# A change to a kernel

A Trainium2 kernel in Tile. Each change is traced through the code before it is run; then its result is given, and at the end why.

## The inputs

From the reference program:

~~~python
D_MODEL = 1024
BATCH = 1
SEQ = 1024
DEPTH = 1
MEM_LEN = 256
M_HEADS = 4
M_DQK = 128
M_DV = 256
CHUNK = 128
CONV_K = 4
D_HEADS = 8
D_HD = 64
D_DV = 2 * D_HD
Q_BLOCK = 128
C_HEADS = 4
C_DQK = 128
C_DV = 256
D_FF = 4 * D_MODEL
N_BRANCH = 3
EPS = 1e-6
M_QK_W = M_HEADS * M_DQK
M_V_W = M_HEADS * M_DV
D_Q_W = D_HEADS * 2 * D_HD
D_V_W = D_HEADS * D_DV
C_Q_W = C_HEADS * C_DQK
C_V_W = C_HEADS * C_DV
IN_SPLIT_SIZES = (M_QK_W, M_QK_W, M_V_W, M_HEADS, M_HEADS, M_V_W, D_Q_W, D_Q_W, D_V_W, C_Q_W)
IN_COLS = sum(IN_SPLIT_SIZES)
kernel_name = 'hybrid_mlstm_diffattn_memxattn_block'
_drawn_inputs = setup_inputs
def setup_inputs(seed: int = 0) -> dict:
    key = jax.random.key(seed)
    ks = iter(jax.random.split(key, 40))
    def nrm(shape, scale):
        return scale * jax.random.normal(next(ks), shape, jnp.float32)
    def gain(shape):
        return 1.0 + nrm(shape, 0.02)
    L = DEPTH
    return {
        'x': nrm((BATCH, SEQ, D_MODEL), 1.0),
        'mem': nrm((BATCH, MEM_LEN, D_MODEL), 1.0),
        'norm_mix_g': gain((L, D_MODEL)),
        'w_in': nrm((L, D_MODEL, IN_COLS), D_MODEL ** -0.5),
        'b_igate': nrm((L, M_HEADS), 0.1),
        'b_fgate': jnp.linspace(3.0, 6.0, M_HEADS, dtype=jnp.float32)[None, :] + nrm((L, M_HEADS), 0.1),
        'conv_w': nrm((L, CONV_K, 2 * M_QK_W), CONV_K ** -0.5),
        'conv_b': nrm((L, 2 * M_QK_W), 0.02),
        'm_norm_g': gain((L, M_V_W)),
        'dq_norm_g': gain((L, D_HD)),
        'dk_norm_g': gain((L, D_HD)),
        'lam_q1': nrm((L, D_HD), 0.1),
        'lam_k1': nrm((L, D_HD), 0.1),
        'lam_q2': nrm((L, D_HD), 0.1),
        'lam_k2': nrm((L, D_HD), 0.1),
        'subln_g': gain((L, D_DV)),
        'cq_norm_g': gain((L, C_DQK)),
        'ck_norm_g': gain((L, C_DQK)),
        'mem_norm_g': gain((L, D_MODEL)),
        'w_mem_kv': nrm((L, D_MODEL, C_Q_W + C_V_W), D_MODEL ** -0.5),
        'w_gate': nrm((L, D_MODEL, N_BRANCH * D_MODEL), D_MODEL ** -0.5),
        'b_gate': nrm((L, N_BRANCH * D_MODEL), 0.02),
        'w_proj_m': nrm((L, M_V_W, D_MODEL), M_V_W ** -0.5),
        'w_proj_d': nrm((L, D_V_W, D_MODEL), D_V_W ** -0.5),
        'w_proj_c': nrm((L, C_V_W, D_MODEL), C_V_W ** -0.5),
        'w_out': nrm((L, D_MODEL, D_MODEL), D_MODEL ** -0.5),
        'norm_mlp_g': gain((L, D_MODEL)),
        'w_up': nrm((L, D_MODEL, D_FF), D_MODEL ** -0.5),
        'w_down': nrm((L, D_FF, D_MODEL), D_FF ** -0.5),
    }
def setup_inputs(seed=0):
    import zlib
    import numpy as np
    out = dict(_drawn_inputs(seed))
    spreads = {}
    factors = {'norm_mix_g': 2.979,
     'b_igate': 64.0,
     'conv_b': 61.391,
     'm_norm_g': 46.861,
     'dq_norm_g': 6.212,
     'dk_norm_g': 6.11,
     'lam_k2': 3.673,
     'subln_g': 34.201,
     'cq_norm_g': 8.0,
     'ck_norm_g': 8.0,
     'mem_norm_g': 8.0,
     'b_gate': 8.0,
     'norm_mlp_g': 8.98}
    for name, (base, spread) in spreads.items():
        noise = np.random.default_rng([zlib.crc32(name.encode()), seed]).standard_normal(out[name].shape)
        drawn = base * np.exp(spread * noise) if base else spread * noise
        out[name] = __import__('jax').numpy.asarray(drawn.astype(out[name].dtype))
    for name, factor in factors.items():
        out[name] = (out[name] * factor).astype(out[name].dtype)
    return out
~~~

## The kernel

This version passes the check below. Parts that the changes do not touch are left out, as marked.

~~~python
import math
from contextlib import ExitStack, contextmanager
import numpy as np
import concourse.bass as bass
import concourse.tile as tile
from concourse import mybir
from concourse.masks import make_identity
F32 = mybir.dt.float32
F32R = mybir.dt.float32r
AF = mybir.ActivationFunctionType
ALU = mybir.AluOpType
AX = mybir.AxisListType
PSUM = bass.MemoryType.PSUM
P = 128
D = 1024
S = 1024
NT = 8
NK = 8
EPS = 1e-6
# ... lines 20 to 28 left out
    def tile(self, shape, dt, tag, name):
        return self.pools[int(tag[-1])].tile(shape, dt, tag=tag, name=name)
# ... lines 31 to 33 left out
    def tile(self, *a, **k):
        self.i += 1
        return self.pools[self.i % len(self.pools)].tile(*a, **k)
# ... lines 37 to 44 left out
class Layer:
    def __init__(self, tc, a, out):
        self.tc, self.nc, self.a, self.out = tc, tc.nc, a, out
        self.V, self.A = tc.nc.vector, tc.nc.scalar
        self.n = 0
    def name(self, s):
        self.n += 1
        return f"{s}_{self.n}"
# ... lines 53 to 72 left out
    def split(self, hi, lo, src, scale=None):
# ... lines 74 to 77 left out
        else:
            nc.scalar.activation(hi, src, AF.Copy, scale=scale)
            nc.vector.scalar_tensor_tensor(out=lo, in0=src, scalar=scale, in1=f32(hi), op0=ALU.mult, op1=ALU.subtract)
# ... lines 81 to 91 left out
    def rsqrt_mean(self, r, ss, width, n):
        g = self.nc.gpsimd
        g.tensor_scalar(r, ss, 1.0 / width, EPS, op0=ALU.mult, op1=ALU.add)
        g.tensor_tensor(out=r, in0=r, in1=self.mhalf[:, 0:n], op=ALU.pow)
# ... lines 96 to 137 left out
    def consts(self, tmp):
# ... lines 139 to 141 left out
        self.mhalf = cp.tile([P, 32], F32, name="mhalf")
        nc.gpsimd.memset(self.mhalf, -0.5)
# ... lines 144 to 159 left out
        nc.vector.scalar_tensor_tensor(
            out=d[:, 33:34], in0=v[:, R_CQ : R_CQ + 1], scalar=128.0**-0.5, in1=v[:, R_CK : R_CK + 1],
            op0=ALU.mult, op1=ALU.mult,
        )
        self.gc = d[:, 33:34]
        nc.vector.scalar_tensor_tensor(
            out=d[:, 34:35], in0=v[:, R_DQ : R_DQ + 1], scalar=64.0**-0.5, in1=v[:, R_DK : R_DK + 1],
            op0=ALU.mult, op1=ALU.mult,
# ... lines 168 to 180 left out
    def norm_rows(self, src, r1, scr):
        nc = self.nc
        nc.scalar.activation(scr, src, AF.Square, accum_out=r1)
        self.rsqrt_mean(r1, r1, D, 1)
        nc.vector.tensor_scalar_mul(src, src, r1)
    def mem_kv(self, pool, tmp, xs):
# ... lines 187 to 201 left out
        self.mv = pool.tile([P, 2, 2, D], F32R, name="mv")
# ... lines 203 to 210 left out
        for t in range(2):
# ... lines 212 to 214 left out
            scr = tmp.tile([P, D], F32, tag="sq", name=self.name("scr"))
# ... lines 216 to 218 left out
            self.rsqrt_mean(r4, r4, 128, 4)
            for h in range(4):
                nc.vector.tensor_scalar_mul(kr[:, h * P : (h + 1) * P], kr[:, h * P : (h + 1) * P], r4[:, h : h + 1])
            pt = self.tp_tile()
            for h in range(4):
                nc.tensor.transpose(pt[:, h * P : (h + 1) * P], kr[:, h * P : (h + 1) * P], self.ident)
            p4 = pt.rearrange("p (h t) -> p h t", h=4)
# ... lines 226 to 233 left out
    def phase_x(self, kv, tmp):
        nc, a = self.nc, self.a
        def load(src, tag):
            x = tmp.tile([P, D], F32, tag=tag, name=self.name(tag))
            nc.sync.dma_start(x, src)
            return x
        def norm(x):
            r = tmp.tile([P, 1], F32, tag="r1", name=self.name("r1"))
            scr = tmp.tile([P, D], F32, tag="sq", name=self.name("scr"))
# ... lines 243 to 248 left out
        xs = [load(a["x"][t * P : (t + 1) * P, :], "xk") for t in range(NT)]
# ... lines 250 to 267 left out
    def branch_c(self, pool):
        nc, a = self.nc, self.a
        V = nc.vector
# ... lines 271 to 273 left out
        def stream():
            for t in range(NT):
# ... lines 276 to 287 left out
                self.rsqrt_mean(r4, r4, 128, 4)
# ... lines 289 to 293 left out
        def turn(t):
            pt = self.tp_tile()
            for h in range(4):
                self.transpose(pt[:, h * P : (h + 1) * P], Q[t][0][:, h * P : (h + 1) * P])
            qT = pool.tile([P, 2, 512], F32R, tag="cqT", name=self.name("cqT"))
            self.split(qT[:, 0], qT[:, 1], pt, self.gc)
            Q[t].append(qT)
        def scores(t):
# ... lines 302 to 310 left out
            V.scalar_tensor_tensor(out=mx[:, 4:8], in0=mx[:, 0:4], scalar=-1.0, in1=r4, op0=ALU.mult, op1=ALU.mult)
            pe = pool.tile([P, D], F32, tag="cpe", name=self.name("cpe"))
# ... lines 313 to 323 left out
        def ptr(hf, h, j):
            pt = self.tp_tile()
            for i in range(4):
                c = h * 256 + j * P
                self.transpose(pt[:, i * P : (i + 1) * P], pr[hf * 4 + i][:, c : c + P])
            t = pool.tile([P, 2, 512], F32R, tag="cpT", name=self.name("cpT"))
            self.split(t[:, 0], t[:, 1], pt)
# ... lines 331 to 346 left out
        add = lambda p, f, *x: items.append((p, lambda: f(*x)))
        for t in range(NT):
# ... lines 349 to 413 left out
    def m_gates(self, pool, gi, gf):
        nc = self.nc
        V = nc.vector
# ... lines 417 to 431 left out
        V.tensor_scalar(s, w, 1.0 / 15, 1.0 / 13, op0=ALU.mult, op1=ALU.add)
# ... lines 433 to 435 left out
        V.scalar_tensor_tensor(out=s, in0=s, scalar=2.0, in1=u, op0=ALU.mult, op1=ALU.mult)
        V.scalar_tensor_tensor(out=s, in0=f_, scalar=0.0, in1=s, op0=ALU.min, op1=ALU.subtract)
        V.memset(z, 0.0)
        V.tensor_tensor_scan(b, s, z, 0.0, op0=ALU.add, op1=ALU.add)
        V.tensor_sub(aa, i_, b)
        V.tensor_tensor_scan(ca, aa, aa, NEG, op0=ALU.max, op1=ALU.max)
# ... lines 442 to 484 left out
    def branch_m(self, pool, gp, tail):
        nc, a = self.nc, self.a
        V, G = nc.vector, nc.gpsimd
# ... lines 488 to 497 left out
        wqk, wv, wo = ({} for _ in range(3))
# ... lines 499 to 539 left out
        def conv(hd, hf, j, ps):
# ... lines 541 to 551 left out
            V.tensor_scalar(
                c, x[:, 3:515], cw(3), self.vec[:, R_CB + ft : R_CB + ft + 1], op0=ALU.mult, op1=ALU.add
            )
            for q in range(3):
                V.scalar_tensor_tensor(out=c, in0=x[:, q : q + 512], scalar=cw(q), in1=c, op0=ALU.mult, op1=ALU.add)
            th = pool.tile([P, 512], F32, tag="cth", name=self.name("cth"))
            nc.scalar.activation(th, c, AF.Tanh, scale=0.5)
            V.scalar_tensor_tensor(out=c, in0=th, scalar=1.0, in1=c, op0=ALU.add, op1=ALU.mult)
# ... lines 560 to 578 left out
        def krows(hd, hf):
            h = H[hd, hf]
            k_ = h["cv"][1]
            pt = self.tp_tile()
            for i in range(4):
                self.transpose(pt[:, i * P : (i + 1) * P], k_[:, i * P : (i + 1) * P])
            ks = pool.tile([P, 2, 512], F32R, tag="ks", name=self.name("ks"))
            for i in range(4):
                s = slice(i * P, (i + 1) * P)
                r = W + hf * 16 + hd + i * 4
                self.split(ks[:, 0, s], ks[:, 1, s], pt[:, s], self.gcol[:, r : r + 1])
# ... lines 590 to 606 left out
        def scores(hd, hf):
            h = H[hd, hf]
            qh, kh, ngb = h[0], h[1], h["ngb"]
            st = self.tp_tile()
            for i in range(4):
                s = slice(i * P, (i + 1) * P)
                self.mm3(st[:, s], (kh[:, 0, s], kh[:, 1, s]), (qh[:, 0, s], qh[:, 1, s]), True, True)
            V.tensor_mul(ngb, ngb, st)
# ... lines 615 to 617 left out
        def chunk(hd, hf, i):
# ... lines 619 to 629 left out
            C, Ch = H.get("C"), H.get("Ch")
            if t < NT - 1:
# ... lines 632 to 635 left out
            if t < NT - 1:
# ... lines 637 to 639 left out
                else:
                    V.scalar_tensor_tensor(
                        out=Cn, in0=C, scalar=self.decay[:, r : r + 1], in1=up, op0=ALU.mult, op1=ALU.add
# ... lines 643 to 653 left out
            if i == 3:
                self.rsqrt_mean(ss[:, 4:8], ss[:, 0:4], 256, 4)
        def final(hd, hf, m):
# ... lines 657 to 664 left out
            pt = self.tp_tile()
            for i in range(4):
                self.transpose(pt[:, i * P : (i + 1) * P], hS[:, i, m * P : (m + 1) * P])
            V.scalar_tensor_tensor(out=tho, in0=tho, scalar=1.0, in1=pt, op0=ALU.add, op1=ALU.mult)
# ... lines 669 to 677 left out
        def stream():
            for t in range(NT):
# ... lines 680 to 701 left out
        add = lambda p, f, *x: items.append((p, lambda: f(*x)))
# ... lines 703 to 723 left out
        for n in range(8):
# ... lines 725 to 727 left out
            kt, st, ch, fi = (9, 2, 14, 34) if n == 0 else (-2, 2, 7, 33) if n == 1 else (-16, -8, 3, 29)
            if n >= 1:
                add(e + kt - 6, inter, hd, hf)
                add(e + st - 4, decays, hd, hf)
            else:
                add(e + 9, inter, hd, hf)
                add(e + 9, decays, hd, hf)
                st = 10
            add(e + kt, krows, hd, hf)
            add(e + st, scores, hd, hf)
# ... lines 738 to 764 left out
    def d_gemm(self, pool, kv):
        nc = self.nc
        V, A = self.V, self.A
        self.after, self.prep = [], []
        def turns(raws, rr, vh):
# ... lines 770 to 772 left out
            def turn(c):
                pt = self.other_tile()
                for i in range(4):
                    self.transpose(pt[:, i * P : (i + 1) * P], raws[i][:, c].rearrange("p a d -> p (a d)"))
                return pt
            def q_(c):
                lo = slice(64 - c * 64, 128 - c * 64)
                pt = turn(c)
                A.activation(qT[:, c], pt, AF.Copy, scale=self.gd)
                V.scalar_tensor_tensor(
                    out=qT[lo, c], in0=pt[lo], scalar=self.gd[lo], in1=f32(qT[lo, c]), op0=ALU.mult, op1=ALU.subtract
# ... lines 784 to 788 left out
            def k_(c):
                pt = turn(2 + c)
                A.copy(kd[:, c], pt)
                V.tensor_sub(kl[:, c], pt, f32(kd[:, c]))
# ... lines 793 to 795 left out
            return [(lambda: q_(0), none), (lambda: q_(1), scale), (lambda: k_(0), none), (lambda: k_(1), none)]
        def evict(ps, i, raws, vh, rr):
# ... lines 798 to 805 left out
            def rest():
                V.tensor_reduce(rr[:, i], scr.rearrange("p (a d) -> p a d", a=4), axis=AX.X, op=ALU.add)
                if i == 3:
                    rl = rr.rearrange("p a b -> p (a b)")
                    self.rsqrt_mean(rl, rl, 64, 16)
# ... lines 811 to 826 left out
    def branch_d(self, pool, dw):
        nc = self.nc
        self.pinned = True
        V, A = self.V, self.A = InOrder(self.tc, nc.vector), InOrder(self.tc, nc.scalar)
# ... lines 831 to 841 left out
        def ahead(tile):
            for _ in range((1, 1, 1, 1, 1, 1, 0, 2)[tile % 8]):
# ... lines 844 to 846 left out
                elif len(self.dw.get(7, ())) == NK:
# ... lines 848 to 852 left out
        def scores(s, c):
# ... lines 854 to 857 left out
            if c == 0:
                info[s] = [
                    [pool.tile([P, D], F32, tag=f"dpe{q}", name=self.name("dpe")) for q in range(2)],
# ... lines 861 to 864 left out
            q_ = qT[:, c, i * P : (i + 1) * P]
            for h2 in range(hf + 1):
                w_ = 512 if h2 < hf else (i + 1) * P
                o = sc[:, h2 * 512 : h2 * 512 + w_]
                self.mm(o, q_, kv[hd * 2 + h2][1][:, c, 0:w_], start=True, stop=False)
                self.mm(o, q_, kv[hd * 2 + h2][2][:, c, 0:w_], start=False, stop=True)
            V.tensor_tensor_reduce(
                out=sc[:, 0:n], in0=sc[:, 0:n], in1=self.tmask[:, D - n : D], scale=1.0, scalar=-3.0e38,
                op0=ALU.add, op1=ALU.max, accum_out=t8[:, c : c + 1],
            )
            V.scalar_tensor_tensor(
                out=t8[:, 2 + c : 3 + c], in0=t8[:, c : c + 1], scalar=-1.0, in1=rr[:, i, c : c + 1],
                op0=ALU.mult, op1=ALU.mult,
# ... lines 878 to 884 left out
        def combine(s):
# ... lines 886 to 888 left out
            V.scalar_tensor_tensor(
                out=t8[:, 7:8], in0=t8[:, 7:8], scalar=t8[:, 4:5], in1=self.nlam, op0=ALU.mult, op1=ALU.mult
            )
            V.scalar_tensor_tensor(
                out=pe[0][:, 0:n], in0=pe[1][:, 0:n], scalar=t8[:, 7:8], in1=pe[0][:, 0:n], op0=ALU.mult, op1=ALU.add
            )
        def turn(s, h2):
            hf, i = divmod(s % 8, 4)
            nb = 4 if h2 < hf else i + 1
            pt = self.tp_tile()
            for j in range(nb):
                c0 = (h2 * 4 + j) * P
                self.transpose(pt[:, j * P : (j + 1) * P], info[s][0][0][:, c0 : c0 + P])
# ... lines 902 to 904 left out
            return (
                lambda: A.copy(aT[:, 0, 0:n], pt[:, 0:n]),
                lambda: V.tensor_sub(aT[:, 1, 0:n], pt[:, 0:n], f32(aT[:, 0, 0:n])),
            )
        def values(s):
# ... lines 910 to 928 left out
            V.scalar_tensor_tensor(
                out=o[:, i], in0=po[:, 128:256], scalar=t8[:, 6:7], in1=o[:, i], op0=ALU.mult, op1=ALU.add
            )
        def norm(hh, part):
            o = oS[hh]
            if part == 0:
# ... lines 935 to 937 left out
            if part == 1:
                so = pool.tile([P, 4], F32, tag="dso", name=self.name("dso"))
                V.tensor_reduce(so, sums[hh].rearrange("p (a d) -> p a d", a=4), axis=AX.X, op=ALU.add)
                self.rsqrt_mean(so, so, 128, 4)
                sums[hh] = so
            if part == 2:
                V.tensor_mul(o, o, sums[hh].unsqueeze(2).broadcast_to([P, 4, P]))
            if part == 3:
                pt = self.tp_tile()
                for i in range(4):
                    self.transpose(pt[:, i * P : (i + 1) * P], o[:, i])
                y = pool.tile([P, 512], F32, tag="y", name=self.name("yd"))
                A.activation(y, pt, AF.Copy, scale=self.gsub)
# ... lines 951 to 1013 left out
        self.V, self.A = nc.vector, nc.scalar
# ... lines 1015 to 1022 left out
    def mlp(self, one, gl, sp, rb, ssq, E):
        tc, nc, a = self.tc, self.nc, self.a
        V0, S0, A0, G0 = nc.vector, nc.sync, nc.scalar, nc.gpsimd
        V, S, A, G = (InOrder(tc, e) for e in (V0, S0, A0, G0))
        half = lambda d, f, hf: d[f, :, hf * 512 : (hf + 1) * 512]
        one_ = lambda n: E(name=n, bufs=1)
        xo2, xo3, acc0, wop1, xtp, xrp, xo0, xo1, wr0, wr1, wop2, top, wop3, ev, wr3, wr2 = (
            one_(n)
            for n in (
                "xo2", "xo3", "acc0", "wop1", "xtp", "xrp", "xo0", "xo1", "wr0", "wr1", "wop2", "top", "wop3", "ev",
                "wr3", "wr2",
            )
        )
        slots = (xo0, xo1, xo2, xo3)
        wrp, wop = Ring([wr0, wr1, wr2, wr3]), Ring([wop1, wop2, wop3])
        self.pinned = True
        mv = self.mm
        ups = [(0, (0, 1)), (1, (0, 1, 2, 3)), (0, (2, 3))] + [(u, (0, 1, 2, 3)) for u in range(2, 16)]
        srcs = [a["wup"][u][:, kp] for u, kps in ups for kp in kps]
        nup = len(srcs)
        srcs += [a["wdown"][g][:, q] for g, qs in self.PASSES for q in qs]
        raws, W = [], []
        def raw(S=S):
            n = len(raws)
            if n < len(srcs):
                r = wrp.tile([P, 8, P], F32, tag="wraw", name=self.name("wraw"))
                S.dma_start(r[:, 0:4], srcs[n])
                raws.append(r)
        def wsum(n, G=G):
            if n < len(srcs):
                r = raws[n]
                G.tensor_add(r[:, 4], r[:, 0], r[:, 3])
                G.tensor_sub(r[:, 5], r[:, 4], r[:, 1])
                G.tensor_sub(r[:, 6], r[:, 1], r[:, 0])
                G.tensor_sub(r[:, 7], r[:, 2], r[:, 5])
        def wsp(A=A, V=V):
            m = len(W)
            if m < len(srcs):
                wo = wop.tile([P, 7, 2, P], F32R, tag="wo", name=self.name("wo"))
                split(wo[:, :, 0], wo[:, :, 1], raws[m][:, 1:8], A, V)
                W.append(wo)
        def split(hi, lo, src, A=A, V=V):
            A.copy(hi, src)
            V.tensor_sub(lo, src, f32(hi))
        def sums(b, V=V, G=G):
            t = xtp.tile([P, 4, 512], F32, tag="xt", name=self.name("xts"))
            G.tensor_sub(t[:, 2], b[:, 2], b[:, 0])
            V.tensor_sub(t[:, 0], b[:, 0], b[:, 1])
            V.tensor_sub(t[:, 1], b[:, 2], t[:, 0])
            V.tensor_sub(t[:, 3], b[:, 3], t[:, 1])
            return t
        X = {}
        def up_x(kp, A=A, V=V, G=G):
            b = xrp.tile([P, 4, 512], F32, tag="xr", name=self.name("xr"))
            S0.dma_start(
                b.rearrange("p (k h) n -> p k (h n)", k=2), self.h2d[2 * kp : 2 * kp + 2].rearrange("k p n -> p k n")
            )
            xo = slots[kp].tile([P, 7, 2, 512], F32R, tag="xo", name=self.name("xo"))
            X[-1, kp] = [(xo[:, j, 0], xo[:, j, 1]) for j in range(7)]
            t = sums(b, V, G)
            return (
                lambda: split(xo[:, 0:3, 0], xo[:, 0:3, 1], b[:, 1:4], A, V),
                lambda: split(xo[:, 3:7, 0], xo[:, 3:7, 1], t, A, V),
            )
        parts = {}
        def down_load(q):
            if q == 0:
                pools = [(gl[0], "gl", 0, 1), (gl[1], "gl", 1, 1), (sp, "ssq", 2, 1), (top, "top", 3, 4)]
            else:
                pools = [(slots[(q - 1) % 4], "xo", 0, 7)]
            parts[q] = []
            for p_, tag, i, n in pools:
                t = p_.tile([P, n, 2, 512], F32R, tag=tag, name=self.name("xd"))
                for c0 in range(0, n, 4):
                    c1 = min(c0 + 4, n)
                    S.dma_start(f32(t[:, c0:c1, 1]), self.rd[q, :, i + c0 : i + c1])
                parts[q] += [t[:, c0 : min(c0 + 2, n)] for c0 in range(0, n, 2)]
            X[1, q] = [(t[:, j, 0], t[:, j, 1]) for t in parts[q] for j in range(t.shape[1])]
        def down_split(q):
            t = parts[q].pop(0)
            split(t[:, :, 0], t[:, :, 1], f32(t[:, :, 1]))
        todo = {}
        def at(n, f):
            todo.setdefault(n, []).append(f)
        n0 = {}
        m = nup
        for g, qs in self.PASSES:
            for q in qs:
                n0.setdefault(q, []).append(m)
                m += 1
        at(nup - 20, lambda: down_load(0))
# ... lines 1114 to 1123 stand in the diff
        def combine(ms, psum):
            m1, m2, m6, m7, m4, m5, m3 = ms
            u2, c11, u3, c21 = m1, m2, m7, m4
            if psum:
                u2, c11, u3, c21 = (tl(n) for n in ("u2", "c11", "u3", "c21"))
                A.copy(u2, m1)
            V.tensor_add(c11, u2, m2)
            V.tensor_add(u2, u2, m6)
            V.tensor_add(u3, u2, m7)
            V.tensor_add(c21, u3, m4)
            yield u2, c11, u3, c21
            V.tensor_add(u3, u3, m5)
            V.tensor_add(u2, u2, m5)
# ... lines 1137 to 1151 stand in the diff
            S.dma_start(self.rd[u, :, 3:7], hid.pop(u))
        tt = top.tile([P, 2704], F32, tag="top", name="pt_dg")
        dg = tt[:, 1536:2560].rearrange("p (t n) -> p t n", t=NT)
        ones = tt[:, 2560:2688]
        G0.memset(ones, 1.0)
        st = tt[:, 2688 : 2688 + NT]
        def rstd():
            bank = yield
            ps = self.pw.tile([P, 512], F32, tag=bank, name=self.name("px"))
# ... lines 1161 to 1167 stand in the diff
            for hf in range(2):
                bank = yield
                ps = self.pw.tile([P, 512], F32, tag=bank, name=self.name("px"))
                for i in range(4):
                    self.mm(ps[:, i * P : (i + 1) * P], ones, dg[:, hf * 4 + i], start=True, stop=True)
                A.copy(rb[:, hf * 512 : (hf + 1) * 512], ps)
            yield
        rs = rstd()
        next(rs)
        un = (A0, V0, G0)
        for m in range(3):
            raw(S0)
            wsum(m, G0)
            if m < 2:
                wsp(A0, V0)
        for kp in range(2):
            for f in up_x(kp, *un):
                f()
        raw(S0)
        wsum(3, G0)
        raw(S0)
        late = list(up_x(2, *un))
        for i in range(2):
            at(i, lambda: late.pop(0)())
        at(2, lambda: late.extend(up_x(3)))
        for i in range(2):
# ... lines 1194 to 1203 stand in the diff
                if f:
                    S.dma_start(f, x)
        def acc_tiles(g):
            if g == 0:
                t = [acc0.tile([P, 512], F32, name=f"acc{i}") for i in range(8)]
                accs["x"] = t.pop()
            if g == 1:
                t = [tl(n) for n in ("u2", "c11", "u3", "c21")]
                r = one.tile([P, D], F32, tag="rb2", name="acc_rb")
                t += [r[:, 0:512], r[:, 512:], accs["x"]]
            if g == 2:
                x = xrp.tile([P, 4, 512], F32, tag="xr", name="acc_xr")
                y = xtp.tile([P, 4, 512], F32, tag="xt", name="acc_xt")
                t = [y[:, i] for i in range(4)] + [x[:, i] for i in range(3)]
            if g == 3:
                t = []
                for p_, tag in ((gl[0], "gl"), (gl[1], "gl"), (sp, "ssq")):
                    x = p_.tile([P, 2, 512], F32, tag=tag, name=self.name("acc_y"))
                    t += [x[:, 0], x[:, 1]]
                t.append(top.tile([P, 512], F32, tag="top", name="acc_t"))
            accs[g] = t
            for j, f, hf in ((1, 0, 1), (6, 0, 0), (4, 1, 1), (5, 1, 0)):
                S.dma_start(t[j], half(self.x1d, 2 * g + f, hf))
        runs = [(u, kps, -1) for u, kps in ups] + [(g, qs, 1) for g, qs in self.PASSES]
        last = len(runs) - 1
        n = -1
        seen = {}
        for r, (u, kps, ph) in enumerate(runs):
            bank = lambda j: f"p{(7 * r + j + 4) % 8}"
            ps = [self.pw.tile([P, 512], F32, tag=bank(j), name=self.name(f"p{j}")) for j in range(7)]
            for run in (kps[0:1], kps[1:2], kps[2:4]) if r == last else [(q,) for q in kps]:
                n += len(run)
                for j, (l, x) in enumerate(self.PROD):
# ... lines 1237 to 1253 stand in the diff
                    part = [tt[:, i * 512 : (i + 1) * 512] for i in range(3)] + [
                        g_.tile([P, 512], F32, tag="gl", name=self.name("pt")) for g_ in gl
                    ]
                    q_ = sp.tile([P, D], F32, tag="ssq", name="pt5")
                    part += [q_[:, 0:512], q_[:, 512:]]
                    for t, m in zip(part, ps):
                        A.copy(t, m)
                elif r == 2:
                    for t, m in zip(part, ps):
                        V.tensor_add(t, t, m)
                    h = combine(part, False)
                    c0 = []
                    at(n + 1, lambda h=h: c0.extend(next(h)))
                    at(n + 2, lambda h=h: next(h))
                    at(n + 3, lambda: squares(0, c0))
                    at(n + 4, lambda: sums_up(0))
                    at(n + 5, lambda: store(0))
                else:
# ... lines 1272 to 1284 stand in the diff
            g = u
            seen[g] = seen.get(g, 0) + 1
            a1, a2, a6, a7, a4, a5, a3 = A_ = accs[g]
            add = V.tensor_add
# ... lines 1289 to 1301 stand in the diff
            if r == last:
                m1, m2, m6, m7, m4, m5, m3 = ps
                A.copy(a1, m1)
                add(a2, a2, m2)
                add(a2, a2, a1)
                o(0, 1, a2)
                add(a1, a1, m6)
                add(a6, a6, a1)
                add(a1, a1, m7)
                add(a4, a4, a1)
                add(a4, a4, m4)
                o(1, 1, a4)
                add(a7, a7, a1)
                add(a7, a7, m5)
                o(1, 0, a7)
                add(a6, a6, m5)
                add(a6, a6, m3)
                o(0, 0, a6)
            elif fin or (g == 3 and seen[g] == 3):
                o = lambda f, hf: half(self.out, 2 * g + f, hf) if fin else None
                ends += [
                    (o(0, 1), a2, a1), (None, a6, a1), (None, a7, a6), (o(1, 1), a4, a7), (o(1, 0), a7, a5),
                    (None, a6, a5), (o(0, 0), a6, a3),
                ]
        assert not todo and not ends, todo
        self.pinned = False
    def k_tiles(self, pool, rawp, src):
        out = []
        for k in range(NK):
            raw = rawp.tile([P, D], F32, tag="kraw", name=self.name("kraw"))
            self.nc.sync.dma_start(raw, src[k])
            t = pool.tile([P, 2, D], F32R, tag="kt", name=self.name("kt"))
            self.split(t[:, 0], t[:, 1], raw)
            out.append(t)
        return out
    def group(self, w, x, use, outer):
        q4 = [(m, hf) for m in range(2) for hf in range(2)]
        def step(ps, m, hf, k):
            c = slice(m * P, (m + 1) * P)
            self.mm3(ps, (w[k][0][:, c], w[k][1][:, c]), (x(k, 0, hf), x(k, 1, hf)), k == 0, k == NK - 1)
        if outer:
            ps = [self.mm_tile() for _ in q4]
            for k in range(NK):
                for p, (m, hf) in zip(ps, q4):
                    step(p, m, hf, k)
            for p, (m, hf) in zip(ps, q4):
                use(m, hf, p)
        else:
            for m, hf in q4:
                p = self.mm_tile()
                for k in range(NK):
                    step(p, m, hf, k)
                use(m, hf, p)
    def tail(self):
        tc, nc, a = self.tc, self.nc, self.a
        V, G = nc.vector, nc.gpsimd
        half = lambda d, f, hf: d[f, :, hf * 512 : (hf + 1) * 512]
        cut = lambda t, i, hf: t[:, i, hf * 512 : (hf + 1) * 512]
        def fetch(d, f, hf):
            t = self.gl.tile([P, 512], F32, tag="gl", name=self.name("gl"))
            nc.sync.dma_start(t, half(d, f, hf))
            return t
        c9 = ExitStack()
        with ExitStack() as c0:
            E = lambda *x, **k: c0.enter_context(tc.tile_pool(*x, **k))
            one = E(name="tone", bufs=1)
            rb = one.tile([P, D], F32, tag="rb2", name="rb2")
            sp = E(name="ssq", bufs=1)
            ssq = sp.tile([P, D], F32, tag="ssq", name="ssq")
            gl = [E(name=f"gl{i}", bufs=1) for i in range(2)]
            self.gl = Ring(gl)
            with ExitStack() as c1:
                E = lambda *x, **k: c1.enter_context(tc.tile_pool(*x, **k))
                self.pmm, self.kmm, self.nmm = Banks(E, "pmm2"), 8, 3
                if True:
                    mtp = E(name="mtp", bufs=1)
                    mlp = E(name="mlp", bufs=16)
                    op = E(name="op", bufs=2)
                    hole = E(name="hole", bufs=1).tile([P, 7 * 256], F32, name="hole")
                    V.memset(hole[:, 0:1], 0.0)
# ... lines 1382 to 1387 left out
                    for bi, b in enumerate((2, 0, 1)):
                        ys = self.k_tiles(ysp, rawp, self.yd[b])
                        for g in range(4):
                            def merge(m, hf, ps):
# ... lines 1392 to 1396 left out
                                V.scalar_tensor_tensor(out=o, in0=t, scalar=1.0, in1=ps, op0=ALU.add, op1=ALU.mult)
                                if bi == 1:
                                    G.tensor_add(mg[ft, hf], mg[ft, hf], t)
# ... lines 1400 to 1405 left out
                    for g in range(4):
                        def res(m, hf, ps):
# ... lines 1408 to 1410 left out
                            V.scalar_tensor_tensor(out=x, in0=ps, scalar=0.5, in1=x, op0=ALU.mult, op1=ALU.add)
                            nc.sync.dma_start(half(self.x1d, f, hf), x)
                            if f == 0:
                                nc.scalar.activation(ssq[:, s], x, AF.Square)
                            else:
                                q = op.tile([P, 512], F32, tag="sq", name=self.name("sq"))
                                nc.scalar.activation(q, x, AF.Square)
                                G.tensor_add(ssq[:, s], ssq[:, s], q)
# ... lines 1419 to 1424 left out
            self.mlp(one, gl, sp, rb, ssq, lambda *x, **k: c9.enter_context(tc.tile_pool(*x, **k)))
            c9.close()
    def run(self):
        tc, nc = self.tc, self.nc
        with ExitStack() as ctx:
            E = lambda *x, **k: ctx.enter_context(tc.tile_pool(*x, **k))
# ... lines 1431 to 1446 left out
            self.yd = [dt(f"y{b}", (8, P, D)) for b in range(3)]
            self.gdr = dt("gates", (24, P, D))
            self.x1d = dt("x1_d", (8, P, D))
            self.h2d = dt("h2_d", (8, P, D))
            self.rd = dt("r_d", (16, P, 7, 512))
            with ExitStack() as c1:
# ... lines 1453 to 1458 left out
                with ExitStack() as c2:
# ... lines 1460 to 1463 left out
                    with tc.tile_pool(name="ptmp", bufs=1) as tmp0, tc.tile_pool(name="ptmp2", bufs=2) as tmp, tc.tile_pool(name="ptmp8", bufs=8) as tmp8:
                        class T:
                            def tile(_, shape, dt, tag, name):
                                p = tmp8 if tag == "xk" else tmp if tag in ("mx", "sq", "r1", "r4") else tmp0
                                return p.tile(shape, dt, tag=tag, name=name)
                        self.phase_x(kv, T())
                    self.gates = self.gate_steps((1, 1, 1, 3, 6))
                    with tc.tile_pool(name="pc", bufs=2) as pc, tc.tile_pool(name="pc1", bufs=1) as pc1, tc.tile_pool(name="pc3", bufs=3) as pc3, tc.tile_pool(name="pc4", bufs=6) as pc4, tc.tile_pool(name="wpc", bufs=8) as self.gwp, tc.tile_pool(name="rpc", bufs=2) as self.grp:
                        class T2:
                            def tile(_, shape, dt, tag, name):
                                p = {"cpe": pc4, "cpT": pc3, "cscr": pc1, "gt": pc1, "cqT": pc1}.get(tag, pc)
                                return p.tile(shape, dt, tag=tag, name=name)
# ... lines 1476 to 1479 left out
                        def tile(_, shape, dt, tag, name):
                            p = pm3 if tag == "pre" else pm if tag in ("tho", "cv", "Ch", "C", "hss", "den") else pm1
                            return p.tile(shape, dt, tag=tag, name=name)
                    self.gpool, self.gwp, self.grp = T3(), self.wp, self.rp
                    self.branch_m(T3(), gm, 1)
                with self.rings(("rpg", 2), ("ptm", 1), ("wpg", 14)) as (self.rp, ptm, self.wp):
# ... lines 1486 to 1493 left out
                    with tc.tile_pool(name="pd", bufs=2) as pd, tc.tile_pool(name="pd3", bufs=3) as pd3, tc.tile_pool(name="pdm", bufs=1) as pdm, tc.tile_pool(name="pd5", bufs=7) as pd5, tc.tile_pool(name="pdv", bufs=5) as pdv, tc.tile_pool(name="pdv2", bufs=17) as pdv2, tc.tile_pool(name="pd4", bufs=4) as pd4:
                        self.tmask = ptm.tile([P, D], F32, name="tmask")
                        nc.gpsimd.memset(self.tmask, 0.0)
                        nc.gpsimd.affine_select(
                            out=self.tmask[:, D - P : D], in_=self.tmask[:, D - P : D], pattern=[[-1, P]],
# ... lines 1499 to 1501 left out
                            def tile(_, shape, dt, tag, name):
                                tag = "dscr2" if tag == "gt" else tag
                                p = pd5 if tag == "draw" else pdv if tag == "drr" else pdv2 if tag == "dv" else pd4 if tag in ("dk", "dkl") else pdm if tag == "dpe1" else pd3 if tag in ("daT", "dst") else pdm if tag in ("dscr", "dscr2", "y") else pd
                                return p.tile(shape, dt, tag=tag, name=name)
# ... lines 1506 to 1551 left out
def kernel(**inputs):
# ... lines 1553 to 1565 left out
    return np.ascontiguousarray(r.results[0]["out_0"].reshape(D, S).T).reshape(1, S, D)
~~~

## The check

Each version is built for the chip and then run in the instruction-level simulator with its race detector on. The run must end, and the outputs must be finite and agree with the reference within bounds. A version can fail by a data race, a semaphore race, a deadlock, NaN or inf, wrong values, a read of memory that it has not written, or a refusal by the build. The simulator fills memory that was never written with NaN and refuses most reads of bytes that still belong to an earlier tile. Tile gives a tile its slot at its first write; tiles of one tag take their slots in the order in which the code first writes them, while other ready work may be reordered; a deadlock over slots is found when the kernel is built.

## Change 1, to the kernel above

~~~diff
--- before.py
+++ after.py
@@ -1114,10 +1114,10 @@
         for i in (15, 15, 14, 11, 10):
             at(nup - i, lambda: down_split(0))
         for q in range(1, 16):
-            at(nup - 5 + q if q < 5 else n0[q - 4][-1], lambda q=q: down_load(q))
+            at(nup + (-4, -3, 2, 5)[q - 1] if q < 5 else n0[q - 4][-1], lambda q=q: down_load(q))
             for i in (3, 2, 2, 2) if q == 1 else (4, 3, 2, 2):
                 at(n0[q][0] - i, lambda q=q: down_split(q))
-        for g, i in ((0, -8), (1, 1), (2, 4), (3, 8)):
+        for g, i in ((0, -24), (1, 1), (2, 4), (3, 7)):
             at(nup + i, lambda g=g: acc_tiles(g))
         def tl(n):
             return ev.tile([P, 512], F32, tag=n, name=self.name(n))
@@ -1137,15 +1137,20 @@
             V.tensor_add(u2, u2, m3)
             yield None
         hid = {}
-        def squares(u, cs):
-            b = hid[u] = xrp.tile([P, 4, 512], F32, tag="xr", name=self.name("rq"))
-            for i in (1, 3, 2, 0):
+        def relu(cs, ii):
+            for i in ii:
                 hf = i % 2
                 V.scalar_tensor_tensor(
                     out=cs[i], in0=cs[i], scalar=0.0, in1=rb[:, hf * 512 : (hf + 1) * 512], op0=ALU.max, op1=ALU.mult
                 )
+        def sq(u, cs):
+            b = hid[u] = xrp.tile([P, 4, 512], F32, tag="xr", name=self.name("rq"))
+            for i in (1, 3, 2, 0):
                 A.activation(b[:, i], cs[i], AF.Square)
             A.dma_start(self.rd[u, :, 0:3], b[:, 1:4])
+        def squares(u, cs):
+            relu(cs, (1, 3, 2, 0))
+            sq(u, cs)
         def sums_up(u, V=V):
             hid[u] = sums(hid[u], V)
         def store(u):
@@ -1161,7 +1166,8 @@
             for t in range(NT):
                 self.mm(ps[:, t : t + 1], ssq[:, t * P : (t + 1) * P], ones[:, 0:1], start=True, stop=True)
             V.tensor_copy(st, ps[:, 0:NT])
-            self.rsqrt_mean(st, st, D, NT)
+            G.tensor_scalar(st, st, 1.0 / D, EPS, op0=ALU.mult, op1=ALU.add)
+            G.tensor_tensor(out=st, in0=st, in1=self.mhalf[:, 0:NT], op=ALU.pow)
             bank = yield
             for t in range(NT):
                 V.tensor_scalar_mul(dg[:, t], self.ident, st[:, t : t + 1])
@@ -1194,10 +1200,7 @@
             at(2 + i, lambda: late.pop(0)())
         accs, ends = {}, []
         def fold(n):
-            if n >= nup + 57:
-                k = n - nup - 54 + (n >= nup + 60) - (n == nup + 58)
-            else:
-                k = 2
+            k = {57: 3, 58: 3, 59: 3, 60: 1, 61: 20}.get(n - nup, 2)
             for _ in range(min(k, len(ends))):
                 f, x, y = ends.pop(0)
                 V.tensor_add(x, x, y)
@@ -1237,17 +1240,20 @@
                     for i, q in enumerate(run):
                         w = W[n - len(run) + 1 + i]
                         self.mm3(ps[j], (w[:, l, 0], w[:, l, 1]), X[ph, q][x], q == kps[0], q == kps[-1])
-                    if (r, q, j) in ((0, 1, 1), (1, 1, 6), (1, 2, 6), (1, 3, 3)):
+                    if (r, q, j) in ((1, 1, 0), (1, 2, 0), (1, 2, 5), (1, 3, 1)):
                         rs.send(bank(7))
                 for i in range(len(run)):
                     m = n - len(run) + 1 + i
                     wsp()
                     raw()
                     wsum(m + 4)
+                if n == nup + 60:
+                    fold(n)
+                    wsp()
                 if run[-1] != kps[-1]:
                     for f in todo.pop(n, []):
                         f()
-                    if n > nup:
+                    if n > nup and n != nup + 60:
                         fold(n)
             if ph < 0:
                 if r == 0:
@@ -1272,13 +1278,18 @@
                     h = combine(ps, True)
                     cs = next(h)
                     next(h)
-                    k = 1 if r in (1, 3) or u == 15 else 0
-                    if k:
+                    k = 1 if r in (1, 3) else 0
+                    if r == 1:
+                        at(n + 1, lambda cs=cs: relu(cs, (1, 3, 2, 0)))
+                        at(n + 2, lambda u=u, cs=cs: sq(u, cs))
+                    elif k:
                         at(n + 1, lambda u=u, cs=cs: squares(u, cs))
+                    elif u < 15:
+                        squares(u, cs)
                     else:
-                        squares(u, cs)
-                    at(n + 1 + k, lambda u=u: sums_up(u, G if u == 15 else V))
-                    at(n + 2 + k, lambda u=u: store(u))
+                        k = 2
+                    at(n + 1 + k, lambda u=u: sums_up(u))
+                    at(n + (2 if u == 15 else 1) + 1 + (k if u < 15 else 0), lambda u=u: store(u))
                 for f in todo.pop(n, []):
                     f()
                 continue
@@ -1289,13 +1300,17 @@
             o = lambda f, hf, t: S.dma_start(half(self.out, 2 * g + f, hf), t)
             fin = seen[g] == (5, 5, 5, 4)[g]
             if r < last:
-                if seen[g] == 1:
-                    V.tensor_sub(a3, a3, a5)
                 for j in range(7):
+                    if seen[g] == 1 and j == 4:
+                        V.tensor_sub(a3, a3, a5)
                     if seen[g] == 1 and j in (0, 2, 3):
                         A.copy(A_[j], ps[j])
                     else:
                         add(A_[j], A_[j], ps[j])
+                    if n == nup + 1 and j in (1, 5):
+                        relu(cs, (1, 3) if j == 1 else (2, 0))
+                if n == nup + 1:
+                    sq(15, cs)
             for f in todo.pop(n, []):
                 f()
             fold(n)
~~~

### Trace

1. The diff, hunk by hunk.
 - `down_load(q)` for q 1 to 4 moves to nup-4, -3, +2, +5 (pools `xo0`..`xo3`). `acc_tiles(0)` moves to nup-24 and `acc_tiles(3)` to nup+7.
 - `squares` is cut into `relu` (in place on `cs`, VectorE) and `sq` (tile `xr`, ScalarE, DMA to `rd`).
 - In `rstd`, `rsqrt_mean` becomes two explicit calls on the in-order `G`, on `st` and `mhalf`.
 - `fold` takes its count from a dict.
 - The four `rs.send(bank(7))` places move from (0,1,1), (1,1,6), (1,2,6), (1,3,3) to (1,1,0), (1,2,0), (1,2,5), (1,3,1). An extra `fold` and `wsp` appear at nup+60.
 - The delays of `relu`, `sq`, `sums_up` and `store` change for r == 1 and u == 15.
 - In the down phase, `V.tensor_sub(a3, a3, a5)` moves to j == 4, and u = 15's `relu` and `sq` run at nup+1.

2. Counts. `ups` gives `srcs` 2 + 4 + 2 + 14*4 = 64 entries, so nup = 64. Run r=0 covers n=0,1; r=1 covers n=2..5; r=2 covers n=6,7; r=16 (u=15) covers n=60..63. Where the down runs are cut depends on `PASSES`, which is left out.

3. `rsqrt_mean` replaced. The old helper used `self.nc.gpsimd` with the same constants, 1/D and EPS, then `ALU.pow` with `mhalf[:, 0:n]`. The new lines have the same operands with n = NT = 8. `st` is SBUF (a slice of `tt`), so GpSimd may read it; `mhalf` is [P, 32] and is set in `consts`. The arithmetic is unchanged.

4. Number of sends. `next(rs)` stops at the first `bank = yield`. Send 1 does the eight ssq products, the copy to `st` and the power. Send 2 does the `dg` multiplies and stops inside hf = 0. Send 3 does hf = 0 and send 4 does hf = 1, ending at the last `yield`. Four sends are still made, in r=1 at q=1 (n=3), q=2 twice (n=4) and q=3 (n=5). `rb` is finished at n=5, and `relu` for r=1 runs at n+1 = 6, later in the code. The count closes.

5. Banks. `bank(j)` is `(7 * r + j + 4) % 8`.
 - r=0: j=0..6 take p4, p5, p6, p7, p0, p1, p2; `bank(7)` is p3.
 - r=1: j=0..6 take p3, p4, p5, p6, p7, p0, p1; `bank(7)` is p2.
 - r=2: j=0 takes p2.
 Formerly send 1 took p3 during r=0, a bank that r=0 does not use. Now it takes p2, which r=0's j=6 product held. Eight tags of one 2 KiB bank each fill PSUM (the Trainium skill's PSUM page gives 8 banks per partition), so each tag can have one slot only. Send 1's tile therefore needs the release of r=0's ps[6].

6. Who releases ps[6] of r=0? At the end of r=0, `for t, m in zip(part, ps): A.copy(t, m)`. `part` is three slices of `tt`, two `gl` tiles, then `q_[:, 0:512]` and `q_[:, 512:]`. So ps[5] (p1) and ps[6] (p2) are copied into `q_`, and `q_ = sp.tile([P, D], F32, tag="ssq", name="pt5")`.

7. Is `q_`'s slot free at that point? `sp = E(name="ssq", bufs=1)` and `ssq = sp.tile([P, D], F32, tag="ssq", name="ssq")` in `tail`; the same `sp` and `ssq` are passed to `self.mlp(one, gl, sp, rb, ssq, ...)`. One slot carries both tiles. `ssq` is first written in `tail`, so it owns the slot first, and it is released only after all its accessors. One accessor is `self.mm(ps[:, t : t + 1], ssq[:, t * P : (t + 1) * P], ones[:, 0:1], ...)` in send 1.

8. Order before the change: send 1 at (0,1,1), n=1, read `ssq` into p3 before the copies at the end of r=0. The release of `ssq` did not depend on these copies. After the change send 1 is at (1,1,0), n=3, after the copies.

9. The chain after the change:
 - the copy into `q_[:, 512:]` waits for `q_`'s slot, hence for the release of `ssq`;
 - the release of `ssq` waits for send 1's eight products;
 - these write a tile of tag p2, which waits for the release of r=0's ps[6];
 - this release waits for the copy of ps[6] into `q_[:, 512:]`.
 The chain returns to its start. Can a reordering of ready work break it? No: every link is a slot or data requirement, none a queue order.

10. A second cycle stands beside it. In r=1, j=6 at q=0 (n=2) writes p1, held by r=0's ps[5] until its copy into `q_[:, 0:512]`. That product is earlier in the code than send 1's products. If TensorE keeps code order, as `self.pinned = True` suggests (the body of `mm` is left out), the queue stops there too. The first cycle does not need this.

11. Could `ssq` be released earlier, so that the late read meets `pt5`'s bytes? A tile's release depends on all its accessors, and the late product is one of them. The result is a wait that cannot be met, not a stale read.

12. The other places, briefly.
 - Extra `wsp` at nup+60 = 124, if the last run has four kps: W has 127 entries after the ordinary call and 128 after the extra one. W[127] takes W[124]'s pool in the ring of three, and W[124]'s products precede it in the code. `wsum(127)` ran at n=123. This closes.
 - u=15: r=16 ends at n=63 with k=2; `sums_up` and `store` are both put at 66, in that order, and `sq` runs at n=65 if a down run ends there, ahead of that step's `todo`, which holds `acc_tiles(1)`. Whether a run ends at n=65 rests on the unseen `PASSES`.
 - `acc_tiles(0)` at n=40 uses `acc0`, a pool of its own.
 - `tensor_sub(a3, a3, a5)` at j == 4 comes before j=5 changes `a5` (index 5 of `A_`) and j=6 changes `a3`, so it still reads the loaded values.

13. Weighing. The slot cycle of step 9 rests on printed lines alone and holds on every schedule: `pt5` shares the only slot of `ssq`, and the first reduction over `ssq` was moved behind the write of `pt5`, into a bank that only the write of `pt5` frees. It is met when slots are assigned, before anything is simulated. The `PASSES` question can only matter later. The forecast is that the build reports a deadlock over slots.

Verdict before the run: it deadlocks (chance of passing: 3 in 100).

### Result

The version deadlocked.

~~~text
DeadlockException: Deadlock detected!
Tile pt5_15676 (needed by I-15682, InstTensorCopy from kernel.py::43) is waiting for a slot of tag 'ssq' of pool 'ssq' (bufs=1); all of that tag's slots are held by ssq_13054.
Tile wo_2492_15766 (needed by I-15767, InstTensorCopy from kernel.py::43) is waiting for a slot of tag 'wo' of pool 'wop3' (bufs=1); all of that tag's slots are held by wo_2473_15633.
Tile wraw_2496_15815 (needed by I-15816, InstDMACopy from kernel.py::43) is waiting for a slot of tag 'wraw' of pool 'wr1' (bufs=1); all of that tag's slots are held by wraw_2474_15636.
Tile p6_2485_15692 (needed by I-15711, InstMatmult from kernel.py::59) is waiting for a slot of tag 'p1' of pool 'pw1' (bufs=1); all of that tag's slots are held by p5_2471_15610.
If the tiles on a line above must be live at the same time, raise bufs= for their tag or give some of them another tag.
  line 1578, in kernel: with tile.TileContext(nc) as tc:
~~~

## Trying a fix

Step 9 found it: `pt5_15676` waits for the slot of `ssq_13054`, whose last reader is the first send at (1, 1, 0). The `p1` wait is step 10's; `wo` and `wraw` queue behind. A repair must place that send before the copies ending r=0.

~~~diff
--- before.py
+++ after.py
@@ -1241,5 +1241,5 @@
                         w = W[n - len(run) + 1 + i]
                         self.mm3(ps[j], (w[:, l, 0], w[:, l, 1]), X[ph, q][x], q == kps[0], q == kps[-1])
-                    if (r, q, j) in ((1, 1, 0), (1, 2, 0), (1, 2, 5), (1, 3, 1)):
+                    if (r, q, j) in ((0, 1, 1), (1, 2, 0), (1, 2, 5), (1, 3, 1)):
                         rs.send(bank(7))
                 for i in range(len(run)):
~~~

The first send again reads `ssq` at n=1 into p3, a bank that r=0 leaves free, so `ssq` is released without `pt5`. Four sends remain, and `rb` is complete at n=5 before `relu` at n=6. The in-order `G` now waits early for `st`, which needs only older work. The main remaining risk is a hidden fault from `PASSES`: `relu` and `sq` for u=15 need a run that ends at nup+1, and the later loads must precede their splits. Chance of passing: 85 in 100.

The patched version passed the check.

The pass confirms that it is enough that the first send reads `ssq` before the copies that need its slot; other storage for those copies would also cut the chain, so the try's "must" is too strong. The patch cures the fault. It gives up one of the four moved sends, and with it that send's later place. The try's "`wo` and `wraw` queue behind" is likely, not shown. No hunk was tested alone, and the patched version was not run on a chip.

## Why change 1 failed

With `bufs=1`, a second tile of a tag gets the slot only after the last reader of the first is done. That reader therefore cannot wait for anything that the second tile's write has to free. The rule comes from the code's pool line and the message. Before the change, the first send stood ahead of `pt5` in the code and used p3, a bank that r=0 leaves alone.

On a chip. The build stops while the instructions are being ordered, so no program exists and nothing reaches a chip.

The trace in hindsight. The forecast of a deadlock was right. Steps 6 to 9 decided it.

Step 1 is false in "`down_load(q)` for q 1 to 4 moves to nup-4, -3, +2, +5": `nup - 5 + q` already gave nup-4 and nup-3 for q 1 and 2; only q 3 and 4 move, from nup-2 and nup-1. Its line on the delays is also too wide: for r == 1 only `sq` moves, from n+1 to n+2, while `relu`, `sums_up` and `store` stay at n+1, n+2 and n+3; for u = 15 `store` stays at n=66. Nor is the `fold` at nup+60 extra when that step lies inside a run, as step 12 supposes: the guard `n != nup + 60` drops the ordinary one, so it is only moved ahead of `todo`.

The message prints the p1 link of step 10 and not the p2 wait of step 9, likely because the p1 product blocks first. Step 10 leaned on the left-out body of `mm`. The failing build already settled step 12's open point, since Tile assigns slots on leaving the `TileContext`, after the Python code has run through: had no down run ended at n=65, `sq(15, cs)` would not have run and `sums_up(15)` at n=66 would have found no entry in `hid`. So the left-out `PASSES` does end a run there. Step 13 is therefore false in "The `PASSES` question can only matter later": that fault would have stopped the build before the slots were assigned. The try's risk that no run ends at nup+1 was closed before the try.

To carry over. When a reader is moved later in the code, check whether a new tile of the same tag, one that needs the slot being read, is written before it, and whether that write is what frees anything, here a bank, that the reader, or work ahead of it in its queue, needs.
